# Adaptive-norm transformer block: three gated token-mixing branches and a squared-ReLU MLP

A Trainium2 kernel in raw Bass, and a series of changes to it. Each change is traced through the code, then its result is given.

SP streams weight chunks of `[P, CK, PW]` fp32 into eight raw SBUF slots, each with its own `raw_full` semaphore. ACT copies each half of the chunks in `split_order` into an F32R ring `whi`, DVE subtracts to form the remainder in `wlo`, and PE forms each product with these weights from three matmuls (high by high, high by low, low by high) that accumulate in the PSUM tensor `main`. `features` and `tokens` walk the chunks of a panel: a half is handed back through `w_used`, or through `blk_done` when it ends an output bank. ACT and DVE evacuate the banks, and with GpSimd they post-process the results, including the recurrent branch, the softmax attention, the pooling branch, layer normalisation and the MLP. Counting semaphores order all of this across the five queues.

## The inputs

The reference program's inputs, by name, type and shape:

~~~text
x: float32 [1, 256, 2048]
c: float32 [1, 2048]
ctx: float32 [1, 256, 2048]
c_ctx: float32 [2048]
w_ada: float32 [1, 2048, 12288]
b_ada: float32 [1, 12288]
w_in: float32 [1, 2048, 13824]
hgrn_lb: float32 [1, 2, 1024]
hgrn_norm: float32 [1, 1024]
pool_w: float32 [1, 4, 256, 256]
pool_scale: float32 [1, 1024]
attn_sink: float32 [1, 8]
w_branch: float32 [1, 3, 1024, 2048]
w_out: float32 [1, 2048, 2048]
ln1_g: float32 [1, 2048]
ln1_b: float32 [1, 2048]
w_ff1: float32 [1, 2048, 8192]
w_ff2: float32 [1, 8192, 2048]
ln2_g: float32 [1, 2048]
ln2_b: float32 [1, 2048]
~~~

## The kernel

This version passes the check below. Parts that the changes do not touch are left out, as marked.

~~~python
from contextlib import ExitStack
import numpy as np
import concourse.bass as bass
from concourse import mybir
F32 = mybir.dt.float32
F32R = mybir.dt.float32r
U8 = mybir.dt.uint8
ALU = mybir.AluOpType
ACT = mybir.ActivationFunctionType
AX = mybir.AxisListType.X
P = 128
D = 2048
T = 256
C = 256
KT = D // P
PW = 512
CK = 4
HEADS = 8
HD = 128
GRID_W = 64
ALPHA = 2.0 ** 0.25
LN_EPS = 1e-5
RMS_EPS = 1e-6
SCALE = HD ** -0.5
NEG = -1e30
WINDOWS = (2, 4, 8, 16)
LEVELS = (128, 64, 32, 16, 8, 4, 2, 1, 0)
RAW = 5
HALVES = 3
EXTRA = 3
PAN_AQ, PAN_AI, PAN_AG, PAN_AF, PAN_B, PAN_CQ, PAN_CKV, PAN_GATE = 0, 2, 4, 6, 10, 12, 14, 15
V_C, V_CC, V_BADA, V_NORM, V_PSC, V_L1G, V_L1B, V_SINK, NV = (
    0, 16, 32, 128, 136, 144, 160, 176, 184)
K_ID, K_TRI, K_COS, K_SIN, K_SEL, NK = 0, 128, 384, 640, 896, 898
R_BG1, R_BG2, R_L1G, R_L1B, R_L2G, R_L2B = range(6)
SUMS = (12, 13, 14, 15, 16, 17, 18, 19, 8, 9, 10, 11, 20, 21, 22, 23)
BRANCHES = (0, 2, 1)
class Stream:
    def __init__(self):
        self.order, self.place, self.nth = [], {}, {}
        self.count = {"s": 0, "p": 0, "a": 0}
        self.split_order = []
        self.ring = RAW + EXTRA
        self.slots, self.uses, self.holder = [], [], []
    def add(self, kind, name, n, src, index):
# ... lines 46 to 54 left out
        if kind == "s":
            self.split_order.append((name, n))
    def slot(self, name, n):
        return self.slots[self.place[name, n]]
    def full(self, name, n):
        return 16 * self.uses[self.place[name, n]]
    def half(self, name, n, h):
        return 2 * self.nth[name, n] + h
    def following(self, name, n):
        i = self.nth[name, n] + 1
        return self.split_order[i] if i < len(self.split_order) else None
def stream():
    st = Stream()
    def panel(name, first, n, src, index):
        st.add("s", name, first + n, src, index)
# ... lines 70 to 80 left out
    def summed():
        nonlocal done
        st.add("a", "sum", done, "w_ada", 4 * SUMS[done // 4] + done % 4)
        done += 1
# ... lines 85 to 116 left out
ST = stream()
class Panels:
    def __init__(self):
        self.used = self.blocks = 0
        self.emptied = {"A": 0, "V": 0}
        self.bank = {}
        self.last, self.base, self.before, self.own = {}, {}, {}, {}
# ... lines 124 to 158 left out
            pn.add("mlp", 32 * f + 4 * i, 4, four, "V")
        for i in range(4):
            pn.add("mlp", 32 * f + 16 + 4 * i, 4, (0, 1) if i % 2 == 0 else (2, 3), "V")
    return pn
PN = panels()
def build(nc, vecs, cst, rcnt, masks, xT, xtok, rows, w_ada, w_in, pool_w, w_br, w_out, w_f1, w_f2, outT):
    weights_of = {"w_ada": w_ada, "w_in": w_in, "w_br": w_br, "w_out": w_out, "w_f1": w_f1, "w_f2": w_f2}
    with ExitStack() as ctx:
        KB = 1024
        SIZE = 222 * KB + 512
        arena = ctx.enter_context(nc.sbuf_tensor("arena", [P, SIZE // 4], F32))
        base = (nc.sbuf_base - SIZE) // 32 * 32
        def at(name, shape, off, dt=F32):
            return nc.alloc_sbuf_tensor_at(name, shape, dt, offset=base + int(off))
        slots = [at(f"raw{n}", [P, CK, PW], off * KB)
                 for n, off in enumerate((0, 8, 16, 24, 32, 160, 168, 184))]
        whi = at("whi", [P, HALVES, 2, PW], 40 * KB, F32R)
        wlo = at("wlo", [P, HALVES, 2, PW], 52 * KB, F32R)
        hCL = at("hCL", [P, KT, 2, C + T], 64 * KB, F32R)
        hC, hL = hCL[:, :, :, 0:C], hCL[:, :, :, C:]
        def ctx_half(name, first, n):
            whole = at(name, [P, n, C + T], 64 * KB + first * 2 * KB)
            return whole[:, :, 0:C]
        q_t = ctx_half("q_t", 0, HEADS)
        ya = ctx_half("ya", 8, HEADS)
        cq = ctx_half("cq", 16, HEADS)
        xb = ctx_half("xb", 24, HEADS)
        pw_sb = ctx_half("pw_sb", 0, 8)
        rc_sb = ctx_half("rc_sb", 8, 4)
        gz = ctx_half("gz", 12, 4)
        g1b = ctx_half("g1b", 16, 8)
        res = at("res", [P, 2, D], 64 * KB)
        acc = at("acc", [P, 2, D], 80 * KB)
# ... lines 192 to 248 left out
        ones = at("ones", [P, P], 222 * KB)
        main = ctx.enter_context(nc.psum_tensor("main", [P, 4, 512], F32))
        side = ctx.enter_context(nc.psum_tensor("side", [P, 4, 512], F32))
        ADA_PS = 448
        def sem(name):
            return ctx.enter_context(nc.semaphore(name))
        raw_full = [sem(f"raw_full{i}") for i in range(RAW + EXTRA)]
        x_in = [sem(f"x_in{i}") for i in range(4)]
        hi_made, lo_made, ada_used, raw_used = sem("hi_made"), sem("lo_made"), sem("ada_used"), sem("raw_used")
        ended = {"w_used": sem("w_used"), "blk_done": sem("blk_done")}
        w_used, blk_done = ended["w_used"], ended["blk_done"]
        freed = {"A": sem("freed_by_act"), "V": sem("freed_by_dve")}
        (vec_in, cst_in, mask_in, pool_ld, ax_ld, g1_ld, ln_ld, g2_ld, stored, silu_sig, silu_in, silu_hi, am_out, am_used,
         h_tmp, h_hi, h_lo, z_log, z_arg, key_in, key_tr, key_cp, st_ps, st_cp, asum_ps, bc_used, lv_arg,
         lv_exp, lv_op, lv_sc, lv_cp, vg_in, o_exp, o_op, o_ps, o_sq, o_ms, o_rs, y_done, gs_sig, at_sw, at_rot,
         at_v, at_sc, at_max, at_exp, at_norm, at_tr, at_cp, at_o, at_y, y_lo, pool_diff, pool_ps, pool_y, m_done,
         m_tr, m_hi, m_lo, ax_in, var_in, rs_out, nm_out, h2_tr, h2_hi, h2_lo, x1_done, hid_lo, y_out, cleared) = (
            sem(x) for x in (
            "vec_in cst_in mask_in pool_ld ax_ld g1_ld ln_ld g2_ld stored silu_sig silu_in silu_hi am_out am_used "
            "h_tmp h_hi h_lo z_log z_arg key_in key_tr key_cp st_ps st_cp asum_ps bc_used lv_arg "
            "lv_exp lv_op lv_sc lv_cp vg_in o_exp o_op o_ps o_sq o_ms o_rs y_done gs_sig at_sw at_rot "
            "at_v at_sc at_max at_exp at_norm at_tr at_cp at_o at_y y_lo pool_diff pool_ps pool_y m_done "
            "m_tr m_hi m_lo ax_in var_in rs_out nm_out h2_tr h2_hi h2_lo x1_done hid_lo y_out cleared").split())
        n_done = [sem("n_done_first"), sem("n_done_second")]
        def head_blocks(t, g, h):
            return t[:, 4 * g:4 * g + 4].rearrange("p e (n a h) -> p (e n) a h", a=2, h=h)
        def level_blocks(t, h):
            return t.rearrange("p e (n a h) -> p (e n) a h", a=2, h=h)
        def keys_of(unit):
            return slice(384, 512) if unit % 2 == 0 else slice(256, 384)
        def heads_of(it, b):
            first = (it % 2) * PW + HD * b
            return slice(first, first + HD)
        def cols(n):
            return slice(PW * n, PW * (n + 1))
        def in_rows(t, n):
            return t[:, 2 * n:2 * n + 2]
        def as_rows(psum):
            return psum.rearrange("p (a b) -> p a b", b=C)
        def spread(n):
            return rows[n:n + 1].to_broadcast([P, D])
        block = ctx.enter_context(nc.Block())
        @block.sync
        def _(sp):
            for n, (kind, name, k, src, index) in enumerate(ST.order):
# ... lines 294 to 305 left out
                slot = ST.slots[n]
                sp.dma_start(slots[slot][:].rearrange("p a b -> p (a b)"),
                             weights_of[src][index]).then_inc(raw_full[slot], 16)
            for n in (1, 3, 5, 7):
                sp.wait_ge(y_out, n + 1)
                sp.dma_start(outT[n // 4, :, cols(n % 4)], res[:, n // 4, cols(n % 4)]).then_inc(stored, 16)
        @block.scalar
        def _(act):
            A = nc.scalar.activation
            drain = nc.scalar.drain
            def split(name, n, halves=(0, 1)):
                slot = ST.slot(name, n)
                act.wait_ge(raw_full[slot], ST.full(name, n))
                for h in halves:
                    q = ST.half(name, n, h)
                    if q >= HALVES:
                        which, count = PN.last[q - HALVES]
                        act.wait_ge(ended[which], count)
                    nc.scalar.copy(whi[:, q % HALVES], slots[slot][:, 2 * h:2 * h + 2]).then_inc(hi_made, 1)
            def split_after(name, n):
                if ST.following(name, n):
                    split(*ST.following(name, n))
            def blk(name, first, b):
                act.wait_ge(blk_done, PN.base[name, first] + b + 1)
            act.dma_start(vv[:], vecs).then_inc(vec_in, 16)
            act.dma_start(cs[:], cst).then_inc(cst_in, 16)
            act.wait_ge(vec_in, 16)
            A(sm[:].rearrange("p v k -> p (v k)"), vv[:, V_C:V_C + 2 * KT], ACT.Sigmoid).then_inc(silu_sig, 1)
            act.wait_ge(silu_in, 1)
            act.wait_ge(cleared, 1)
            nc.scalar.copy(sR[:, :, 0:2], sm[:].rearrange("p v k -> p k v")).then_inc(silu_hi, 1)
            def sums_out(n):
                act.wait_ge(raw_used, 4 * n + 4)
                if n >= 2:
                    act.wait_ge(am_used, n - 1)
                nc.scalar.copy(am[:, n % 2], side[:, 1 + n % 2]).then_inc(am_out, 1)
            def modulated(kc):
                for kt in range(4 * kc, 4 * kc + 4):
                    act.wait_ge(h_tmp, kt + 1)
                    nc.scalar.copy(hCL[:, kt, 0], ht[:, kt % 2].rearrange("p v t -> p (v t)")).then_inc(h_hi, 1)
            act.wait_ge(cst_in, 16)
            sums_out(0)
# ... lines 348 to 357 left out
            for n in range(3, 12):
                split_after("vals", n)
                if n % 4 == 3:
                    t = n // 4
                    for b in range(4):
# ... lines 363 to 367 left out
                        else:
                            dst = av[:, 2 * (b - 2):2 * (b - 1)].rearrange("p a n -> p (a n)")
                        nc.scalar.copy(dst, main[:, b]).then_inc(freed["A"], 1)
            def key_copy(it):
                act.wait_ge(key_tr, it + 1)
                nc.scalar.copy(kcT[:], side[:, 0:2].rearrange("p a b -> p (a b)")).then_inc(key_cp, 1)
            def state_copy(it):
                act.wait_ge(st_ps, it + 1)
                nc.scalar.copy(st[:, 4 * it:4 * it + 4].rearrange("p a b -> p (a b)"), side[:, 2]).then_inc(st_cp, 1)
            def gate_log(it, b):
                L = zLs[b % 2]
                drain()
                A(L[:], z4[:, b], ACT.Abs)
                drain()
                A(L[:], L[:], ACT.Exp, scale=-1.0)
                drain()
                A(L[:], L[:], ACT.Ln, bias=1.0).then_inc(z_log, 1)
            def gate_keys(it, b):
                act.wait_ge(z_arg, it * 4 + b + 1)
                A(kctx[:, b], zLs[b % 2][:, 0:C], ACT.Exp).then_inc(key_in, 1)
            act.wait_ge(cleared, 2)
            nc.scalar.preload_act_table_set("natural_log_exp_and_others")
            for it in range(4):
# ... lines 391 to 403 left out
                for b in range(4):
                    blk("forget", 4 * it, b)
                    nc.scalar.copy(z4[:, b], main[:, b]).then_inc(freed["A"], 1)
            for k in range(8):
                split_after("query", k)
                if k == 0:
                    key_copy(2)
                if k == 1:
                    state_copy(2)
                if 1 <= k < 5:
                    gate_keys(3, k - 1)
                if k < 4:
                    gate_log(3, k)
                if k == 3:
                    for b in range(4):
                        blk("query", 0, b)
                        nc.scalar.copy(q_t[:, b], main[:, b, 0:T]).then_inc(freed["A"], 1)
                if k == 5:
                    key_copy(3)
                if k == 6:
                    state_copy(3)
            def inverse_rms(i):
                act.wait_ge(o_ms, i + 1)
                A(o_r[i], side[:, 0:2].rearrange("p a (c b) -> p (a c) b", b=T), ACT.Ln, scale=1.0 / HD, bias=RMS_EPS)
                drain()
                A(o_r[i], o_r[i], ACT.Exp, scale=-0.5).then_inc(o_rs, 1)
            def swap(h):
                g4 = cq[:, 4 * h:4 * h + 4]
                drain()
                nc.scalar.copy(qs[0:64], g4[64:128])
                nc.scalar.copy(qs[64:128], g4[0:64])
                nc.scalar.copy(ks[0:64, 0], ak[64:128, h, C:])
                nc.scalar.copy(ks[64:128, 0], ak[0:64, h, C:]).then_inc(at_sw, 1)
            for i in range(2):
                for k in range(12):
                    split_after("mix", 12 * i + k)
                    if i and k == 0:
                        inverse_rms(0)
                    if k < 9:
                        act.wait_ge(lv_arg, i * 9 + k + 1)
                        t = lv[k % 2][:].rearrange("p a e t -> p (a e t)")
                        A(t, t, ACT.Exp).then_inc(lv_exp, 1)
                    if k == 10:
                        act.wait_ge(lv_sc, i * 9 + 9)
                        A(lv[0][:, 0], lf[:, 4 * i:4 * i + 4], ACT.Exp)
                        A(lv[0][:, 1], lf[:, 4 * i + 8:4 * i + 12], ACT.Exp).then_inc(o_exp, 1)
                    if k == 11:
                        act.wait_ge(o_ps, i + 1)
                        A(o_s[i], side[:, 2:4].rearrange("p a (c b) -> p (a c) b", b=T), ACT.Square).then_inc(o_sq, 1)
# ... lines 453 to 456 left out
                    if k == 7:
                        for b in range(4):
                            blk("mix", 12 * i + 4, b)
                            nc.scalar.copy(cq[:, i * 4 + b], main[:, b, 0:T]).then_inc(freed["A"], 1)
            act.wait_ge(vg_in, 2)
            swap(0)
            def gate_out(j, pp):
                first = 24 * j + 6 * pp
                for t in range(2):
                    blk("gates", first, t)
                    A(sg[:, t], main[:, t], ACT.Sigmoid).then_inc(freed["A"], 1)
            for h in range(2):
                for k in range(12):
# ... lines 470 to 472 left out
                    if h == 0 and k == 5:
                        act.wait_ge(y_lo, 1)
                        act.dma_start(pw_sb, pool_w).then_inc(pool_ld, 16)
                        act.dma_start(rc_sb, rcnt).then_inc(pool_ld, 16)
# ... lines 477 to 479 left out
                    if 5 <= k <= 11 and k % 2 == 1:
                        e = (k - 5) // 2
                        act.wait_ge(at_o, h * 4 + e + 1)
                        nc.scalar.copy(cq[:, h * 4 + e], side[:, 3, 0:T]).then_inc(at_y, 1)
                    u = k - 3
                    if 0 <= u < 8:
                        act.wait_ge(at_tr, h * 8 + u + 1)
                        nc.scalar.copy(prT[:, (u // 2) % 2, :, (u % 2) * P:(u % 2 + 1) * P],
                                       side[:, 2].rearrange("p (a b) -> p a b", a=4)).then_inc(at_cp, 1)
                    u = k - 2
                    if 0 <= u < 8:
                        act.wait_ge(at_max, h * 8 + u + 1)
                        c = col[:, u % 2]
                        A(pr[:, u % 2], side[:, u % 2], ACT.Exp, bias=c[:, 2:3], scale=SCALE,
                          accum_out=c[:, 3:4])
                        sink = h * 4 + (V_SINK + u // 2)
                        A(c[:, 4:5], vv[:, sink:sink + 1], ACT.Exp, bias=c[:, 2:3]).then_inc(at_exp, 1)
                    if k in (3, 9):
                        gate_out(0, 2 * h + k // 6)
            for pp in range(4):
                for k in range(6):
# ... lines 501 to 503 left out
                    if pp == 0 and k == 1:
                        act.wait_ge(y_lo, 2)
                        act.dma_start(g1b, spread(R_BG1).rearrange("p (a b) -> p a b", b=C)).then_inc(g1_ld, 16)
            for b in range(8):
                act.wait_ge(pool_ps, b // 2 * 2 + 2 if b < 6 else b + 1)
                A(xb[:, b], side[:, (b % 7) // 2, (b % 7) % 2 * T:(b % 7) % 2 * T + T], ACT.Identity,
                  scale=vv[:, V_PSC + b:V_PSC + b + 1]).then_inc(pool_y, 1)
            act.dma_start(ax[:], xtok).then_inc(ax_ld, 16)
            def merged_hi(pp):
                act.wait_ge(m_tr, pp + 1)
                src = side[:, 2 * (pp % 2):2 * (pp % 2) + 2].rearrange("p a (c b) -> p (a c) b", b=T)
                nc.scalar.copy(mR[:, 4 * pp:4 * pp + 4, 0], src).then_inc(m_hi, 1)
            for pp in range(4):
                for k in range(6):
# ... lines 518 to 526 left out
            for n in range(15):
                split_after("out", n)
                if n == 0:
                    act.wait_ge(blk_done, PN.base["gates", 70] + 2)
                    act.dma_start(lng[:], spread(R_L1G)).then_inc(ln_ld, 16)
                    act.dma_start(lnb[:], spread(R_L1B)).then_inc(ln_ld, 16)
                    merged_hi(3)
            def inverse_std(n, t):
                act.wait_ge(var_in, 2 * n + t + 1)
                A(rs[:, t:t + 1], mv[:, t, 1:2], ACT.Ln, bias=LN_EPS)
                drain()
                A(rs[:, t:t + 1], rs[:, t:t + 1], ACT.Exp, scale=-0.5).then_inc(rs_out, 1)
            inverse_std(0, 0)
            split("mlp", 0, halves=(0,))
            act.wait_ge(nm_out, 1)
            drain()
            for q in range(4):
                A(res[:, 0, cols(q)], res[:, 0, cols(q)], ACT.Identity, scale=rs[:, 0:1],
                  bias=nm[:, 0:1]).then_inc(n_done[0], 1)
            split("mlp", 0, halves=(1,))
            inverse_std(0, 1)
# ... lines 548 to 553 left out
                def affine(out, n):
                    k = 4 * q + n
                    return A(out, src[:, n], ACT.Identity, scale=mods2[:, KT + k:KT + k + 1],
                             bias=mods2[:, k:k + 1])
# ... lines 558 to 586 left out
        def _(pool):
# ... lines 588 to 590 left out
            TT = nc.gpsimd.tensor_tensor
            drain = nc.gpsimd.drain
            def two_parts(out, src, count):
                one = ones[:, 0:1].unsqueeze(2) if len(src.shape) == 3 else ones[:, 0:1]
                one = one.to_broadcast(list(src.shape))
                TT(out[0], src, one, ALU.mult)
                drain()
                TT(out[1], src, out[0].bitcast(F32), ALU.subtract).then_inc(count, 1)
            def level_args(i, k):
                h = LEVELS[k]
# ... lines 601 to 634 left out
            def rotate(h):
# ... lines 636 to 639 left out
                if h:
                    pool.wait_ge(at_sc, 8)
                TT(qr[:], cq[:, 4 * h:4 * h + 4], cos4, ALU.mult)
                TT(qs[:], qs[:], sin4, ALU.mult)
# ... lines 644 to 648 left out
            def group_values(h):
                nc.gpsimd.tensor_copy(avg[:], av[:, :, HD * h:HD * (h + 1)]).then_inc(at_v, 1)
            rotate(0)
            pool.wait_ge(o_ps, 2)
# ... lines 653 to 655 left out
            rotate(1)
            pool.wait_ge(at_o, 4)
            group_values(1)
            pool.wait_ge(at_y, 8)
            drain()
            two_parts([yR[1][:, :, n] for n in range(2)], cq, y_lo)
            def merge(j, pp):
                for t in range(2):
                    drain()
                    pool.wait_ge(freed["V"], PN.own["gates", 24 * j + 6 * pp + 4] + t + 1)
                    rows_m = m_t[:, t, cols(pp)].rearrange("p (a b) -> p a b", b=C)
                    TT(rows_m, rows_m, gz[:, 2 * t:2 * t + 2], ALU.add).then_inc(m_done, 1)
            pool.wait_ge(pool_ld, 32)
            nc.gpsimd.memset(pin[:], 0.0)
            for n in range(4):
# ... lines 671 to 688 left out
                if n == 3:
                    last.then_inc(pool_diff, 1)
                merge(1, n)
            pool.wait_ge(pool_y, 8)
            two_parts([yR[0][:, :, n] for n in range(2)], xb, y_lo)
            for pp in range(4):
                merge(2, pp)
            def residual_rows(t):
                pool.wait_ge(n_done[t], 4)
                pool.wait_ge(ln_ld, 32)
                TT(ax[:, t], res[:, t], lng[:], ALU.mult)
                drain()
                TT(ax[:, t], ax[:, t], lnb[:], ALU.add).then_inc(x1_done, 1)
            for f in range(4):
                for i in range(4):
                    first = 32 * f + 4 * i
                    for b in range(4):
                        drain()
                        pool.wait_ge(freed["V"], PN.own["mlp", first] + b + 1)
                        TT(sq[:, b], sq[:, b], sq[:, b], ALU.mult)
                        drain()
                        if f and i == 0 and b == 0:
                            pool.wait_ge(blk_done, PN.base["mlp", first - 4] + 2)
                        two_parts([hid[:, i * 4 + b, n] for n in range(2)], sq[:, b], hid_lo)
                if f == 0:
                    for t in range(2):
                        residual_rows(t)
        @block.vector
        def _(dve):
            TT, TS, STT = nc.vector.tensor_tensor, nc.vector.tensor_scalar, nc.vector.scalar_tensor_tensor
            drain = nc.vector.drain
            def split(name, n, halves=(0, 1)):
                slot = ST.slot(name, n)
                for h in halves:
                    q = ST.half(name, n, h)
                    dve.wait_ge(hi_made, q + 1)
                    TT(wlo[:, q % HALVES], slots[slot][:, 2 * h:2 * h + 2], whi[:, q % HALVES].bitcast(F32),
                       ALU.subtract).then_inc(lo_made, 1)
            def split_after(name, n):
                if ST.following(name, n):
                    split(*ST.following(name, n))
            def blk(name, first, b):
                dve.wait_ge(blk_done, PN.base[name, first] + b + 1)
            def ada_sum(n):
                slot, k = ST.slot("sum", n), n % 4
                dve.wait_ge(raw_full[slot], ST.full("sum", n))
                if k == 0 and n:
                    dve.wait_ge(asum_ps, n // 4)
                for j in range(CK):
                    s = sm[:, 0, k * CK + j:k * CK + j + 1]
                    if k == 0 and j == 0:
                        last = TS(asum[:], slots[slot][:, j], s, None, ALU.mult)
# ... lines 741 to 744 left out
            def gate1_out(n):
                dve.wait_ge(g1_ld, 16)
                dve.wait_ge(asum_ps, 9 + n)
                TT(in_rows(g1b, n), in_rows(g1b, n), as_rows(side[:, 2]), ALU.add).then_inc(bc_used, 1)
            def gate2_out(n):
                dve.wait_ge(g2_ld, 16)
                dve.wait_ge(asum_ps, 13 + n)
                TT(g2b[:, cols(n)], g2b[:, cols(n)], side[:, 2], ALU.add).then_inc(bc_used, 1)
# ... lines 753 to 767 left out
                def lo(k):
                    dve.wait_ge(h_hi, k + 1)
                    TT(hCL[:, k, 1], ht[:, k % 2].rearrange("p v t -> p (v t)"), hCL[:, k, 0].bitcast(F32),
                       ALU.subtract).then_inc(h_lo, 1)
# ... lines 772 to 835 left out
            def level_operands(i, k):
                t = lv[k % 2]
                dve.wait_ge(lv_exp, i * 9 + k + 1)
                if LEVELS[k]:
                    TT(t[:, 0], t[:, 0], q_t[:, 4 * i:4 * i + 4], ALU.mult).then_inc(lv_op, 1)
                else:
                    TT(t[:, 1], t[:, 0], t[:, 1], ALU.add).then_inc(lv_op, 1)
# ... lines 843 to 855 left out
            def outputs(i):
                dve.wait_ge(o_rs, i + 1)
                TT(o_r[i], o_r[i], side[:, 2:4].rearrange("p a (c b) -> p (a c) b", b=T), ALU.mult)
                drain()
                for e in range(4):
                    last = STT(ya[:, i * 4 + e], o_r[i][:, e], vv[:, i * 4 + (V_NORM + e):i * 4 + (V_NORM + e + 1)],
                               ya[:, i * 4 + e], ALU.mult, ALU.mult)
                last.then_inc(y_done, 1)
# ... lines 864 to 911 left out
            for h in range(2):
                for k in range(12):
# ... lines 914 to 917 left out
                    if 0 <= u < 8:
# ... lines 919 to 934 left out
                        drain()
                        TS(pr[:, u % 2], pr[:, u % 2], c[:, 6:7], None, ALU.mult).then_inc(at_norm, 1)
                    if k % 6 == 5:
                        branch_out(0, 2 * h + k // 6)
# ... lines 939 to 948 left out
            def merged_lo(pp):
                dve.wait_ge(m_hi, pp + 1)
                src = side[:, 2 * (pp % 2):2 * (pp % 2) + 2].rearrange("p a (c b) -> p (a c) b", b=T)
                TT(mR[:, 4 * pp:4 * pp + 4, 1], src, mR[:, 4 * pp:4 * pp + 4, 0].bitcast(F32),
                   ALU.subtract).then_inc(m_lo, 1)
# ... lines 954 to 985 left out
            def second_rows(q):
                TS(res[:, 1, cols(q)], res[:, 1, cols(q)], mv[:, 1, 0:1], rs[:, 1:2],
                   ALU.subtract, ALU.mult).then_inc(n_done[1], 1)
# ... lines 989 to 1011 left out
            def hidden_out(f, i):
                first = 32 * f + 4 * i
                for b in range(4):
                    if 16 * f + 4 * i + b >= 4:
                        dve.wait_ge(hid_lo, 16 * f + 4 * i + b - 3)
                    blk("mlp", first, b)
                    nc.vector.tensor_scalar_max(sq[:, b], main[:, b, 0:T], 0.0).then_inc(freed["V"], 1)
# ... lines 1019 to 1043 left out
            def residual(t, i):
                drain()
                TT(acc[:, t, cols(i)], acc[:, t, cols(i)], g2b[:, cols(i)], ALU.mult)
                drain()
                STT(ax[:, t, cols(i)], ax[:, t, cols(i)], ALPHA, acc[:, t, cols(i)], ALU.mult, ALU.add)
# ... lines 1049 to 1074 left out
                        residual((n - 17) % 2, (n - 17) // 2)
            dve.wait_ge(ln_ld, 64)
            for t in range(2):
                ff_out(3, 3, t)
                last_rows(t)
        @block.tensor
        def _(pe):
            mm = nc.tensor.matmul
            def bank(name, first, b):
                need = PN.before[name, first][b]
                if need:
                    pe.wait_ge(freed[need[0]], need[1])
            def half_ready(name, n, h):
                q = ST.half(name, n, h)
                pe.wait_ge(lo_made, q + 1)
                return q % HALVES
            def three(out, w_hi, w_lo, x_hi, x_lo, start, stop):
                mm(out, w_hi, x_hi, start=start, stop=False)
                mm(out, w_hi, x_lo, start=False, stop=False)
                return mm(out, w_lo, x_hi, start=False, stop=stop)
            def features(name, first, x, lo, hi, ready=None, between=lambda k: None, middle=lambda k: None):
                for n in range(4):
                    for h in range(2):
                        if ready is not None:
                            ready(n, h)
                        par = half_ready(name, first + n, h)
                        for b in range(4):
                            if n == 0 and h == 0:
                                bank(name, first, b)
                            for j in range(2):
                                kt = 4 * n + 2 * h + j
# ... lines 1106 to 1114 left out
                    between(n)
            def tokens(name, first, chunks, banks, x, ready=None, between=lambda k: None, apart=0):
                def half(n, h, t):
                    par = half_ready(name, first + n, h)
                    if n == 0 and h == 0:
                        bank(name, first, t)
                    for j in range(2):
                        kt = 4 * n + 2 * h + j
                        start, stop = kt == 0, kt == 4 * chunks - 1
                        own = slice(P * t, P * (t + 1))
                        out = main[:, banks + t]
                        mm(out, x[:, kt, 0, own], whi[:, par, j], start=start, stop=False)
                        mm(out, x[:, kt, 0, own], wlo[:, par, j], start=False, stop=False)
                        last = mm(out, x[:, kt, 1, own], whi[:, par, j], start=False, stop=stop)
                    end = n == chunks - 1 and h == 1
                    if end:
                        last.then_inc(blk_done, 1)
                    elif t == 1:
                        last.then_inc(w_used, 1)
                for n in range(chunks - apart):
                    if ready is not None:
                        ready(n)
                    for h in range(2):
                        for t in range(2):
                            half(n, h, t)
                    between(n)
                for t in range(2):
                    for n in range(chunks - apart, chunks):
                        if ready is not None and t == 0:
                            ready(n)
                        for h in range(2):
                            half(n, h, t)
            def ada_chunk(n):
                p, k = n // 4, n % 4
                slot = ST.slot("ada", n)
                pe.wait_ge(raw_full[slot], ST.full("ada", n))
                if k == 0 and p >= 2:
                    pe.wait_ge(am_out, p - 1)
# ... lines 1153 to 1157 left out
            def turn(p):
                pe.wait_ge(am_out, p + 1)
                first = 32 * (p % 2) + 8 * (p // 2)
                for b in range(4):
                    last = mm(side[:, 0, first + 2 * b:first + 2 * b + 2], am[:, p % 2, P * b:P * (b + 1)],
                              cs[:, K_SEL:K_SEL + 2], start=True, stop=True)
                last.then_inc(am_used, 1)
# ... lines 1165 to 1177 left out
            def inputs_ready(n, h):
                pe.wait_ge(h_lo, 4 * n + 2 * h + 2)
# ... lines 1180 to 1202 left out
            def ada_turn(n):
                pe.wait_ge(ada_used, n * 4 + 4)
                for b in range(4):
                    at_col = ADA_PS + 4 * n + b
                    last = mm(side[:, 3, at_col:at_col + 1], asum[:, P * b:P * (b + 1)], ones[:, 0:1],
                              start=True, stop=True)
                last.then_inc(asum_ps, 1)
            def ada_spread(n):
                pe.wait_ge(ada_used, n * 4 + 4)
                if n > 8:
                    pe.wait_ge(bc_used, n - 8)
                mm(side[:, 2], ones[:], asum[:], start=True, stop=True).then_inc(asum_ps, 1)
# ... lines 1215 to 1252 left out
            def keys_turned(it):
                pe.wait_ge(key_in, it * 4 + 4)
                for n in range(8):
                    last = nc.tensor.transpose(side[:, n // 4, P * (n % 4):P * (n % 4 + 1)],
                                               kctx[:, n // 2, P * (n % 2):P * (n % 2 + 1)], cs[:, K_ID:K_ID + P])
                last.then_inc(key_tr, 1)
            def states(it):
                pe.wait_ge(key_cp, it + 1)
                for b in range(4):
                    for tile in range(2):
                        last = mm(side[:, 2, HD * b:HD * (b + 1)], kcT[:, C * b + P * tile:C * b + P * (tile + 1)],
                                  vc[:, tile, heads_of(it, b)], start=tile == 0, stop=tile == 1)
                last.then_inc(st_ps, 1)
            for it in range(4):
                def between(k):
                    if k == 0:
                        if it:
# ... lines 1270 to 1276 left out
            def query(k):
                if k == 0:
                    ada_turn(7)
                    states(2)
                if k == 4:
                    keys_turned(3)
                if k == 5:
                    states(3)
# ... lines 1285 to 1312 left out
            for i in range(2):
# ... lines 1314 to 1323 left out
                for n in range(3):
                    features("mix", 12 * i + 4 * n, hCL, C, C + T, between=lambda k, n=n: beside(4 * n + k))
            def branch(j, pp, between):
                first = 24 * j + 6 * pp
                tokens("gates", first, 4, 0, hL, between=between)
                tokens("gates", first + 4, 2, 2, yR[j % 2], ready=lambda k: pe.wait_ge(y_lo, j + 1),
                       between=lambda k: between(4 + k))
            for h in range(2):
                def attend(k):
                    u = k
                    if u < 8:
# ... lines 1335 to 1337 left out
                        if u >= 2:
                            pe.wait_ge(at_exp, h * 8 + u - 1)
                        mm(side[:, u % 2], qr[:, u // 2, P * (u % 2):P * (u % 2 + 1)], ak[:, h],
                           start=True, stop=True).then_inc(at_sc, 1)
                    u = k - 2
                    if 0 <= u < 8:
                        pe.wait_ge(at_norm, h * 8 + u + 1)
                        if u:
                            pe.wait_ge(at_cp, h * 8 + u)
                        for n in range(4):
                            last = nc.tensor.transpose(side[:, 2, P * n:P * (n + 1)], pr[:, u % 2, P * n:P * (n + 1)],
                                                       cs[:, K_ID:K_ID + P])
                        last.then_inc(at_tr, 1)
                    u = k - 3
                    if 0 <= u < 8 and u % 2:
                        e = u // 2
                        pe.wait_ge(at_cp, h * 8 + u + 1)
                        if u == 1:
                            pe.wait_ge(at_v, h + 1)
                        if e:
                            pe.wait_ge(at_y, h * 4 + e)
                        for n in range(4):
                            last = mm(side[:, 3, 0:T], avg[:, n], prT[:, e % 2, n], start=n == 0, stop=n == 3)
                        last.then_inc(at_o, 1)
                for p in range(2):
                    branch(0, 2 * h + p, lambda k, p=p: attend(6 * p + k))
            for pp in range(4):
                def spread_gate(k):
                    if k == 4 and pp % 2:
                        pe.wait_ge(at_y, 8)
                        ada_spread(8 + pp // 2)
                branch(1, pp, spread_gate)
            pe.wait_ge(pool_diff, 1)
            pe.wait_ge(bc_used, 2)
            for b in range(8):
                if b == 7:
                    pe.wait_ge(pool_y, 2)
                out = side[:, (b % 7) // 2, (b % 7) % 2 * T:(b % 7) % 2 * T + T]
                for n in range(2):
                    last = mm(out, pw_sb[:, b // 2 * 2 + n, P * (b % 2):P * (b % 2 + 1)], pd[:, b // 2 * 2 + n],
                              start=n == 0, stop=n == 1)
                last.then_inc(pool_ps, 1)
            def merged(pp):
                pe.wait_ge(m_done, 8 + 2 * pp + 2)
                if pp >= 2:
                    pe.wait_ge(m_lo, pp - 1)
                if pp % 2:
                    pe.wait_ge(bc_used, 3 + pp // 2)
                if pp == 0:
                    pe.wait_ge(pool_y, 8)
                for f in range(4):
                    for t in range(2):
                        out = side[:, 2 * (pp % 2) + f // 2, T * (f % 2) + P * t:T * (f % 2) + P * (t + 1)]
                        last = nc.tensor.transpose(out, m_t[:, t, PW * pp + P * f:PW * pp + P * (f + 1)],
                                                   cs[:, K_ID:K_ID + P])
                last.then_inc(m_tr, 1)
            for pp in range(4):
                def beside_last(k):
                    if k == 2 and pp:
                        merged(pp - 1)
                    if k == 4 and pp % 2:
                        pe.wait_ge(pool_y, 8)
                        if pp == 3:
                            pe.wait_ge(m_lo, 2)
                        ada_spread(10 + pp // 2)
                branch(2, pp, beside_last)
            for i in range(4):
                tokens("out", 4 * i, 4, 2 * (i % 2), mR, ready=lambda k: pe.wait_ge(m_lo, k + 1),
                       between=lambda k: merged(3) if i == 0 and k == 0 else None, apart=1 if i == 3 else 0)
            def normalized(q, t):
                if q >= 2 and t == 0:
                    pe.wait_ge(h2_lo, 2 * q - 2)
                pe.wait_ge(n_done[t], q + 1)
                for f in range(4):
                    out = side[:, 2 * (q % 2) + f // 2, T * (f % 2) + P * t:T * (f % 2) + P * (t + 1)]
                    last = nc.tensor.transpose(out, res[:, t, PW * q + P * f:PW * q + P * (f + 1)],
                                               cs[:, K_ID:K_ID + P])
                if t == 1:
                    last.then_inc(h2_tr, 1)
            normalized(0, 0)
            normalized(1, 0)
            normalized(0, 1)
            normalized(1, 1)
            for f in range(4):
                for i in range(4):
                    def after(k):
                        if f == 0 and i == 0 and k < 2:
                            normalized(2 + k, 0)
                            normalized(2 + k, 1)
                    features("mlp", 32 * f + 4 * i, h2, 0, T, ready=lambda k, h: pe.wait_ge(h2_lo, 2 * k + h + 1),
                             between=after)
                for i in range(4):
                    tokens("mlp", 32 * f + 16 + 4 * i, 4, 2 * (i % 2), hid,
                           ready=lambda k: pe.wait_ge(hid_lo, 16 * f + 4 * k + 4),
                           between=lambda k: ada_spread(12 + f) if i == 0 and k == 0 else None,
                           apart=1 if f == i == 3 else 0)
def constants():
    cst = np.zeros((P, NK), np.float32)
    cst[:, K_ID:K_ID + P] = np.eye(P)
    q, k = np.arange(P)[:, None], np.arange(P)[None, :]
    cst[:, K_TRI:K_TRI + P] = np.where(k <= q, 0.0, NEG)
    cst[:, K_TRI + P:K_TRI + 2 * P] = np.where(k >= q, 0.0, NEG)
    freq = (10000.0 ** (-np.arange(HD // 4, dtype=np.float32) / (HD // 4))).astype(np.float32)
    t = np.arange(T)
    ang = np.concatenate([(t // GRID_W).astype(np.float32)[:, None] * freq,
                          (t % GRID_W).astype(np.float32)[:, None] * freq], -1).T
    cst[:, K_COS:K_COS + T] = np.concatenate([np.cos(ang)] * 2)
    cst[:, K_SIN:K_SIN + T] = np.concatenate([-np.sin(ang), np.sin(ang)])
    for group in range(4):
        cst[32 * group:32 * group + 2, K_SEL:K_SEL + 2] = np.eye(2)
    rcnt = np.zeros((P, 4, T), np.float32)
    for n, w in enumerate(WINDOWS):
        rcnt[:, n] = 1.0 / (np.clip(t + w // 2, 0, T) - np.clip(t - w // 2, 0, T))
    masks = np.zeros((P, 7, P), np.float32)
    for n, size in enumerate((64, 32, 16, 8, 4, 2, 1)):
        masks[:, n] = q // size == k // size
    return cst, rcnt, masks.reshape(P, 7 * P)
def chunks(w):
    K, N = w.shape
    w = w.reshape(K // (CK * P), CK, P, N // PW, PW).transpose(3, 0, 2, 1, 4)
    return np.ascontiguousarray(w).reshape(-1, P, CK * PW)
def columns(v):
    return v.reshape(-1, P).T
def kernel(**inputs):
# ... lines 1462 to 1485 left out
    args = [nc.dram_tensor(k, v.shape, mybir.dt.from_np(v.dtype), kind="ExternalInput").ap()
            for k, v in arrays.items()]
    args.append(nc.dram_tensor("out_0", (2, P, D), F32, kind="ExternalOutput").ap())
# ... lines 1489 to 1493 left out
~~~

## The check

Each version is built for the chip and then run in the instruction-level simulator with its race detector on. The run must end, and the outputs must be finite and agree with the reference within bounds. A version can fail by a data race (a PSUM bank conflict among them), a semaphore race, a deadlock, NaN or inf, wrong values, a read of memory that it has not written, or a refusal by the build. The simulator fills memory that was never written with NaN and refuses most reads of bytes that still belong to an earlier tile.

## Change 1, to the kernel above

~~~diff
--- before.py
+++ after.py
@@ -25,9 +25,8 @@
 NEG = -1e30
 WINDOWS = (2, 4, 8, 16)
 LEVELS = (128, 64, 32, 16, 8, 4, 2, 1, 0)
-RAW = 5
-HALVES = 3
-EXTRA = 3
+RAW = 4
+EXTRA = 4
 PAN_AQ, PAN_AI, PAN_AG, PAN_AF, PAN_B, PAN_CQ, PAN_CKV, PAN_GATE = 0, 2, 4, 6, 10, 12, 14, 15
 V_C, V_CC, V_BADA, V_NORM, V_PSC, V_L1G, V_L1B, V_SINK, NV = (
     0, 16, 32, 128, 136, 144, 160, 176, 184)
@@ -171,9 +170,9 @@
         def at(name, shape, off, dt=F32):
             return nc.alloc_sbuf_tensor_at(name, shape, dt, offset=base + int(off))
         slots = [at(f"raw{n}", [P, CK, PW], off * KB)
-                 for n, off in enumerate((0, 8, 16, 24, 32, 160, 168, 184))]
-        whi = at("whi", [P, HALVES, 2, PW], 40 * KB, F32R)
-        wlo = at("wlo", [P, HALVES, 2, PW], 52 * KB, F32R)
+                 for n, off in enumerate((0, 8, 16, 24, 160, 168, 184, 208))]
+        whi = at("whi", [P, 4, 2, PW], 32 * KB, F32R)
+        wlo = at("wlo", [P, 4, 2, PW], 48 * KB, F32R)
         hCL = at("hCL", [P, KT, 2, C + T], 64 * KB, F32R)
         hC, hL = hCL[:, :, :, 0:C], hCL[:, :, :, C:]
         def ctx_half(name, first, n):
@@ -318,10 +317,10 @@
                 act.wait_ge(raw_full[slot], ST.full(name, n))
                 for h in halves:
                     q = ST.half(name, n, h)
-                    if q >= HALVES:
-                        which, count = PN.last[q - HALVES]
+                    if q >= 4:
+                        which, count = PN.last[q - 4]
                         act.wait_ge(ended[which], count)
-                    nc.scalar.copy(whi[:, q % HALVES], slots[slot][:, 2 * h:2 * h + 2]).then_inc(hi_made, 1)
+                    nc.scalar.copy(whi[:, q % 4], slots[slot][:, 2 * h:2 * h + 2]).then_inc(hi_made, 1)
             def split_after(name, n):
                 if ST.following(name, n):
                     split(*ST.following(name, n))
@@ -423,10 +422,13 @@
                 if k == 6:
                     state_copy(3)
             def inverse_rms(i):
+                nc.scalar.preload_act_table_set("natural_log_exp_and_others")
                 act.wait_ge(o_ms, i + 1)
-                A(o_r[i], side[:, 0:2].rearrange("p a (c b) -> p (a c) b", b=T), ACT.Ln, scale=1.0 / HD, bias=RMS_EPS)
+                A(o_r[i], side[:, 0:2].rearrange("p a (c b) -> p (a c) b", b=T), ACT.Ln, scale=4.0 / HD,
+                  bias=4.0 * RMS_EPS)
                 drain()
                 A(o_r[i], o_r[i], ACT.Exp, scale=-0.5).then_inc(o_rs, 1)
+                nc.scalar.preload_act_table_set("exp_and_others")
             def swap(h):
                 g4 = cq[:, 4 * h:4 * h + 4]
                 drain()
@@ -434,6 +436,7 @@
                 nc.scalar.copy(qs[64:128], g4[0:64])
                 nc.scalar.copy(ks[0:64, 0], ak[64:128, h, C:])
                 nc.scalar.copy(ks[64:128, 0], ak[0:64, h, C:]).then_inc(at_sw, 1)
+            nc.scalar.preload_act_table_set("exp_and_others")
             for i in range(2):
                 for k in range(12):
                     split_after("mix", 12 * i + k)
@@ -722,7 +725,7 @@
                 for h in halves:
                     q = ST.half(name, n, h)
                     dve.wait_ge(hi_made, q + 1)
-                    TT(wlo[:, q % HALVES], slots[slot][:, 2 * h:2 * h + 2], whi[:, q % HALVES].bitcast(F32),
+                    TT(wlo[:, q % 4], slots[slot][:, 2 * h:2 * h + 2], whi[:, q % 4].bitcast(F32),
                        ALU.subtract).then_inc(lo_made, 1)
             def split_after(name, n):
                 if ST.following(name, n):
@@ -1087,7 +1090,7 @@
             def half_ready(name, n, h):
                 q = ST.half(name, n, h)
                 pe.wait_ge(lo_made, q + 1)
-                return q % HALVES
+                return q % 4
             def three(out, w_hi, w_lo, x_hi, x_lo, start, stop):
                 mm(out, w_hi, x_hi, start=start, stop=False)
                 mm(out, w_hi, x_lo, start=False, stop=False)
@@ -1403,7 +1406,7 @@
                 branch(2, pp, beside_last)
             for i in range(4):
                 tokens("out", 4 * i, 4, 2 * (i % 2), mR, ready=lambda k: pe.wait_ge(m_lo, k + 1),
-                       between=lambda k: merged(3) if i == 0 and k == 0 else None, apart=1 if i == 3 else 0)
+                       between=lambda k: merged(3) if i == 0 and k == 0 else None, apart=2 if i == 3 else 0)
             def normalized(q, t):
                 if q >= 2 and t == 0:
                     pe.wait_ge(h2_lo, 2 * q - 2)
@@ -1430,7 +1433,7 @@
                     tokens("mlp", 32 * f + 16 + 4 * i, 4, 2 * (i % 2), hid,
                            ready=lambda k: pe.wait_ge(hid_lo, 16 * f + 4 * k + 4),
                            between=lambda k: ada_spread(12 + f) if i == 0 and k == 0 else None,
-                           apart=1 if f == i == 3 else 0)
+                           apart=2 if f == i == 3 else 0)
 def constants():
     cst = np.zeros((P, NK), np.float32)
     cst[:, K_ID:K_ID + P] = np.eye(P)
~~~

The change makes the `whi`/`wlo` ring four halves deep, trades a permanent raw slot for an extra at 208 KB, raises `apart` to 2, preloads activation tables and rescales the `Ln` in `inverse_rms`. Two things are to be checked: whether `o_r` under scale `4.0 / HD` still gives `outputs` the reference's `ya`, and whether the 208 KB slot overlaps no buffer live during its use.

With S for the sum of squares in `side[:, 0:2]`, `inverse_rms` now takes `ACT.Ln` with `scale=4.0 / HD` and `bias=4.0 * RMS_EPS`. The Trainium skill's page "ScalarE: Activation LUTs" gives an ACTIVATE as func(scale * in + bias), so the logarithm's argument is 4(S/128 + 1e-6). `ACT.Exp` with `scale=-0.5` turns that into 0.5 / sqrt(S/128 + 1e-6). The kernel above has the same expression without the 4, so every element of `o_r[i]` is now half as large. The `preload_act_table_set` lines choose tables and carry no factor.

The 208 KB slot holds 4 · 512 · 4 = 8192 bytes, so it spans 208 to 216 KB. Among the printed buffers `ones` starts at 222 KB and `hCL` ends at 128 KB.

`outputs` multiplies `o_r[i]` by `side[:, 2:4]`, then by the `V_NORM` column and by the old `ya`. The diff adds no 2 to any of these, so all eight heads of `ya` are halved. `merge` sums branches with `ALU.add`, and `cq` and `xb` enter at full size, so later normalisation cannot cancel the factor. The output is wrong.

Verdict: it gives wrong values.

Result: the version gave wrong values.

~~~text
output 0 (1, 256, 2048): relative error 2.534e-01 (under 2e-2 is asked for); farthest at (0, 161, 1154): -2.318571090698242 for -4.86639928817749
~~~

## Change 2, to the kernel above

This one passes the check and is taken as given; later changes start from it.

~~~diff
--- before.py
+++ after.py
@@ -25,9 +25,8 @@
 NEG = -1e30
 WINDOWS = (2, 4, 8, 16)
 LEVELS = (128, 64, 32, 16, 8, 4, 2, 1, 0)
-RAW = 5
-HALVES = 3
-EXTRA = 3
+RAW = 4
+EXTRA = 4
 PAN_AQ, PAN_AI, PAN_AG, PAN_AF, PAN_B, PAN_CQ, PAN_CKV, PAN_GATE = 0, 2, 4, 6, 10, 12, 14, 15
 V_C, V_CC, V_BADA, V_NORM, V_PSC, V_L1G, V_L1B, V_SINK, NV = (
     0, 16, 32, 128, 136, 144, 160, 176, 184)
@@ -171,9 +170,9 @@
         def at(name, shape, off, dt=F32):
             return nc.alloc_sbuf_tensor_at(name, shape, dt, offset=base + int(off))
         slots = [at(f"raw{n}", [P, CK, PW], off * KB)
-                 for n, off in enumerate((0, 8, 16, 24, 32, 160, 168, 184))]
-        whi = at("whi", [P, HALVES, 2, PW], 40 * KB, F32R)
-        wlo = at("wlo", [P, HALVES, 2, PW], 52 * KB, F32R)
+                 for n, off in enumerate((0, 8, 16, 24, 160, 168, 184, 208))]
+        whi = at("whi", [P, 4, 2, PW], 32 * KB, F32R)
+        wlo = at("wlo", [P, 4, 2, PW], 48 * KB, F32R)
         hCL = at("hCL", [P, KT, 2, C + T], 64 * KB, F32R)
         hC, hL = hCL[:, :, :, 0:C], hCL[:, :, :, C:]
         def ctx_half(name, first, n):
@@ -318,10 +317,10 @@
                 act.wait_ge(raw_full[slot], ST.full(name, n))
                 for h in halves:
                     q = ST.half(name, n, h)
-                    if q >= HALVES:
-                        which, count = PN.last[q - HALVES]
+                    if q >= 4:
+                        which, count = PN.last[q - 4]
                         act.wait_ge(ended[which], count)
-                    nc.scalar.copy(whi[:, q % HALVES], slots[slot][:, 2 * h:2 * h + 2]).then_inc(hi_made, 1)
+                    nc.scalar.copy(whi[:, q % 4], slots[slot][:, 2 * h:2 * h + 2]).then_inc(hi_made, 1)
             def split_after(name, n):
                 if ST.following(name, n):
                     split(*ST.following(name, n))
@@ -722,7 +721,7 @@
                 for h in halves:
                     q = ST.half(name, n, h)
                     dve.wait_ge(hi_made, q + 1)
-                    TT(wlo[:, q % HALVES], slots[slot][:, 2 * h:2 * h + 2], whi[:, q % HALVES].bitcast(F32),
+                    TT(wlo[:, q % 4], slots[slot][:, 2 * h:2 * h + 2], whi[:, q % 4].bitcast(F32),
                        ALU.subtract).then_inc(lo_made, 1)
             def split_after(name, n):
                 if ST.following(name, n):
@@ -1087,7 +1086,7 @@
             def half_ready(name, n, h):
                 q = ST.half(name, n, h)
                 pe.wait_ge(lo_made, q + 1)
-                return q % HALVES
+                return q % 4
             def three(out, w_hi, w_lo, x_hi, x_lo, start, stop):
                 mm(out, w_hi, x_hi, start=start, stop=False)
                 mm(out, w_hi, x_lo, start=False, stop=False)
@@ -1430,7 +1429,7 @@
                     tokens("mlp", 32 * f + 16 + 4 * i, 4, 2 * (i % 2), hid,
                            ready=lambda k: pe.wait_ge(hid_lo, 16 * f + 4 * k + 4),
                            between=lambda k: ada_spread(12 + f) if i == 0 and k == 0 else None,
-                           apart=1 if f == i == 3 else 0)
+                           apart=2 if f == i == 3 else 0)
 def constants():
     cst = np.zeros((P, NK), np.float32)
     cst[:, K_ID:K_ID + P] = np.eye(P)
~~~

## Change 3, on top of change 2

~~~diff
--- before.py
+++ after.py
@@ -260,13 +260,13 @@
         (vec_in, cst_in, mask_in, pool_ld, ax_ld, g1_ld, ln_ld, g2_ld, stored, silu_sig, silu_in, silu_hi, am_out, am_used,
          h_tmp, h_hi, h_lo, z_log, z_arg, key_in, key_tr, key_cp, st_ps, st_cp, asum_ps, bc_used, lv_arg,
          lv_exp, lv_op, lv_sc, lv_cp, vg_in, o_exp, o_op, o_ps, o_sq, o_ms, o_rs, y_done, gs_sig, at_sw, at_rot,
-         at_v, at_sc, at_max, at_exp, at_norm, at_tr, at_cp, at_o, at_y, y_lo, pool_diff, pool_ps, pool_y, m_done,
+         at_v, at_sc, at_max, at_exp, at_norm, at_tr, at_cp, at_o, at_y, y_hi, y_lo, pool_diff, pool_ps, pool_y, m_done,
          m_tr, m_hi, m_lo, ax_in, var_in, rs_out, nm_out, h2_tr, h2_hi, h2_lo, x1_done, hid_lo, y_out, cleared) = (
             sem(x) for x in (
             "vec_in cst_in mask_in pool_ld ax_ld g1_ld ln_ld g2_ld stored silu_sig silu_in silu_hi am_out am_used "
             "h_tmp h_hi h_lo z_log z_arg key_in key_tr key_cp st_ps st_cp asum_ps bc_used lv_arg "
             "lv_exp lv_op lv_sc lv_cp vg_in o_exp o_op o_ps o_sq o_ms o_rs y_done gs_sig at_sw at_rot "
-            "at_v at_sc at_max at_exp at_norm at_tr at_cp at_o at_y y_lo pool_diff pool_ps pool_y m_done "
+            "at_v at_sc at_max at_exp at_norm at_tr at_cp at_o at_y y_hi y_lo pool_diff pool_ps pool_y m_done "
             "m_tr m_hi m_lo ax_in var_in rs_out nm_out h2_tr h2_hi h2_lo x1_done hid_lo y_out cleared").split())
         n_done = [sem("n_done_first"), sem("n_done_second")]
         def head_blocks(t, g, h):
@@ -1402,7 +1402,7 @@
                 branch(2, pp, beside_last)
             for i in range(4):
                 tokens("out", 4 * i, 4, 2 * (i % 2), mR, ready=lambda k: pe.wait_ge(m_lo, k + 1),
-                       between=lambda k: merged(3) if i == 0 and k == 0 else None, apart=1 if i == 3 else 0)
+                       between=lambda k: merged(3) if i == 0 and k == 0 else None, apart=2 if i == 3 else 0)
             def normalized(q, t):
                 if q >= 2 and t == 0:
                     pe.wait_ge(h2_lo, 2 * q - 2)
~~~

The change declares one more semaphore, `y_hi`, which no printed line waits on or increments, and raises `apart` to 2 for the last `out` panel. Two things are to be checked: whether the unpacked names and the string of semaphore names stay in step within the core's semaphore supply, and whether the four halves of the last two `out` chunks can be held in `whi`/`wlo` until the second token tile has read them.

The unpacked tuple and the split string both gain `y_hi` between `at_y` and `y_lo`. By line the two hold 14, 13, 15, 15 and 14 names, 71 each, so every later name still meets its own semaphore. With eight `raw_full`, four `x_in`, `hi_made`, `lo_made`, `ada_used`, `raw_used`, two in `ended`, two in `freed` and two in `n_done`, the printed declarations reach 93. The Trainium skill's overview gives a core 256. The version it starts from had no `y_hi`, and the diff only declares it, so no count changes.

For `i == 3`, `tokens` runs chunks 12 and 13 for both tiles, then tile 0 on 14 and 15, then tile 1. ACT's `split` makes half q after `PN.last[q - 4]`: the halves of 14 wait for those of 12, and the halves of 15 for those of 13. Those four are released by `w_used` at `t == 1` before the tile passes begin. The four halves of 14 and 15 fill the ring of four exactly. The first three are released again by `w_used` on a tile 1 matmul; the last goes through `blk_done`, whose count in `PN.last` the diff leaves alone and where tile 0's increment still precedes tile 1's. Tile 1's matmuls are issued after tile 0's on the same half, so both tiles read intact weights.

Verdict: it passes the check.

Result: the version passed the check.

## Change 4, on top of change 2

~~~diff
--- before.py
+++ after.py
@@ -1402,7 +1402,7 @@
                 branch(2, pp, beside_last)
             for i in range(4):
                 tokens("out", 4 * i, 4, 2 * (i % 2), mR, ready=lambda k: pe.wait_ge(m_lo, k + 1),
-                       between=lambda k: merged(3) if i == 0 and k == 0 else None, apart=1 if i == 3 else 0)
+                       between=lambda k: merged(3) if i == 0 and k == 0 else None, apart=2 if i == 3 else 0)
             def normalized(q, t):
                 if q >= 2 and t == 0:
                     pe.wait_ge(h2_lo, 2 * q - 2)
~~~

The change raises `apart` from 1 to 2 for the last `out` panel, so each token tile runs its last two chunks together. Two things are to be checked: whether the four halves of those chunks can all be made before any of them is released through `w_used`, and whether the `w_used` and `blk_done` counts in `PN.last` and `PN.base` fit the new matmul order.

Chunks 14 and 15 make four halves, and the ring index is `q % 4`. `split` on ACT waits for `PN.last[q - 4]`, so halves of 14 need those of 12, and halves of 15 need those of 13. `range(chunks - apart)` still runs 12 and 13 for both tiles first, and `w_used` releases their four halves there. ACT's `for n in range(15)` therefore makes all four. Tile 1's pass then waits only on `lo_made` counts already reached, since `ready` is tied to `t == 0` and `bank` to `n == 0`. The releases cannot stall.

Per panel `half` gives seven `w_used` and two `blk_done`, whatever `apart` is. The `w_used` order stays by chunk and half, each at `t == 1`, and `blk_done` stays tile 0 then tile 1. Only the two `w_used` of chunk 14 move behind tile 0's `blk_done`. The Trainium skill's page "TensorE: Matmul & The Clock Gate" says matmuls complete in program order, so each count still means both tiles have read that half. ACT first needs chunk 14's release at `split("mlp", 0, halves=(0,))`, after its `out` loop.

Verdict: it passes the check.

Result: the version passed the check.
